# A change to a kernel

A Trainium2 kernel in Tile. Each change is traced through the code before it is run; then its result is given, and at the end why.

## The inputs

From the reference program:

~~~python
D_MODEL = 1024
BATCH = 1
SEQ = 512
DEPTH = 2
HEAD_DIM = 64
GROUP_HEADS = 4
GROUP_WIDTH = GROUP_HEADS * HEAD_DIM
N_GROUPS = 4
D_MIX = N_GROUPS * GROUP_WIDTH
NSA_HEADS = GROUP_HEADS
GDN_HEADS = GROUP_HEADS
MLSTM_HEADS = GROUP_HEADS
CMP_STRIDE = 16
CMP_BLOCK = 2 * CMP_STRIDE
CMP_HIDDEN = 256
SLC_BLOCK = 64
N_SLC = 16
N_LOCAL_SLC = 2
WINDOW = 512
Q_BLOCK = 128
FORCE = 1e6
N_BUCKETS = 32
MAX_DISTANCE = 128
SC_WIDTH = 3
GDN_CONV = 4
GDN_CHUNK = 64
MLSTM_CHUNK = 64
D_FF = 2816
N_SUBLAYERS = 3
EPS = 1e-6
D_IN = sum(s for _, s in IN_LAYOUT)
D_MIX_2 = D_MODEL
D_SGU = D_MIX_2 // 2
SGU_GROUPS = 4
SGU_GROUP_DIM = D_SGU // SGU_GROUPS
CHUNK = 128
D_ATTN = D_MIX_2 - D_SGU
N_HEADS = 4
HEAD_DIM_2 = D_ATTN // N_HEADS // 2
V_HEAD_DIM = 2 * HEAD_DIM_2
ROT_DIM = HEAD_DIM_2 // 4
ROPE_THETA = 500000.0
CONV_WIDTH = 3
D_IN_2 = 2 * D_SGU + 3 * D_ATTN
_first_inputs = second_inputs
_narrow_inputs = second_inputs
_drawn_inputs = setup_inputs
def setup_inputs(seed=0):
    out = dict(first_inputs(seed))
    for name, value in second_inputs(seed + 1).items():
        if name != "x":
            out[name + "_2"] = value
    return out
def setup_inputs(seed=0):
    import zlib
    import numpy as np
    out = dict(_drawn_inputs(seed))
    spreads = {}
    factors = {'q_norm_g': 8.0,
     'k_norm_g': 8.0,
     'gdn_norm_g': 8.0,
     'mlstm_norm_g': 8.0,
     'mix_norm_g': 2.828,
     'lambda_q1_2': 4.917,
     'lambda_k1_2': 3.483}
    for name, (base, spread) in spreads.items():
        noise = np.random.default_rng([zlib.crc32(name.encode()), seed]).standard_normal(out[name].shape)
        drawn = base * np.exp(spread * noise) if base else spread * noise
        out[name] = jnp.asarray(drawn.astype(out[name].dtype))
    for name, factor in factors.items():
        out[name] = (out[name] * factor).astype(out[name].dtype)
    return out
~~~

## The kernel

This version passes the check below. Parts that the changes do not touch are left out, as marked.

~~~python
import math
from contextlib import ExitStack
import numpy as np
import concourse.bass as bass
import concourse.tile as tile
from concourse import mybir
from concourse._compat import with_exitstack
F32 = mybir.dt.float32
R = mybir.dt.float32r
I32 = mybir.dt.int32
AF = mybir.ActivationFunctionType
ALU = mybir.AluOpType
AX = mybir.AxisListType
PSUM = bass.MemoryType.PSUM
L, T, D, F = 2, 512, 1024, 2816
NF = F // 128
HALVES = ((0, 12), (12, 22))
EPS = 1e-6
NEG = -1e30
NT = 55
LNEXP = "natural_log_exp_and_others"
SILU = "silu_and_others"
GELU = "gelu_apprx_tanh_and_others"
LAMBDA_INIT = [0.8 - 0.6 * float(np.exp(-0.3 * l)) for l in range(L)]
def _layout(parts):
    at, n = {}, 0
    for name, w in parts:
        at[name] = (n, w)
        n += w
    return at, n
COLS, NCOLS = _layout([
    ("norm_g", 48), ("ada_b", 144), ("b_in", 56), ("xb", 2), ("alog", 2), ("qn", 2), ("kn", 2),
    ("gdn_g", 2), ("ml_g", 2), ("mix_g", 8), ("sc_w", 12), ("gdn_w", 48), ("pos", 64), ("t5", 4),
    ("attn_n", 16), ("ffn_n", 16), ("fin_n", 8), ("sgu_g", 8), ("subln", 2), ("cw", 264), ("cb", 88),
    ("lam", 8),
])
CONST, NCONST = _layout([
    ("ident", 128), ("ones", 128), ("blk64", 128), ("negT", 128), ("posS", 128), ("m1", 128), ("m2", 128),
    ("m4", 128), ("m8", 128), ("m16", 128), ("m32", 128), ("cneg", 128), ("tril", 128), ("rot", 128),
    ("sgn", 1), ("invf", 1), ("sumq", 32), ("cmask", 128), ("sel", 8),
])
def _constants():
    c = np.zeros((128, NCONST), np.float32)
    def put(name, a):
        s, w = CONST[name]
        c[: a.shape[0], s : s + w] = a.reshape(a.shape[0], w)
    p = np.arange(128)[:, None]
    f = np.arange(128)[None, :]
    same = (p // 64) == (f // 64)
    put("ident", (p == f))
    put("ones", np.ones((128, 128)))
    put("blk64", same)
    put("negT", np.where(same & (f >= p), 0.0, NEG))
    put("posS", np.where(same & (f < p), 0.0, -NEG))
    put("m1", ((p // 2 == f // 2) & (p % 2 == 1) & (f % 2 == 0)))
    for s in (2, 4, 8, 16, 32):
        put(f"m{s}", ((p // (2 * s) == f // (2 * s)) & (f % (2 * s) >= s) & (p % (2 * s) < s)))
# ... lines 58 to 77 left out
    rows = np.arange(128)[:, None]
# ... lines 79 to 81 left out
def _onehot():
    i = np.arange(1024)
    r = 511 - i
    nn = np.maximum(r, 0)
    nf = np.maximum(nn, 1).astype(np.float32)
    large = 16 + (np.log(nf / np.float32(16)) / np.float32(math.log(8.0)) * np.float32(16)).astype(np.int32)
    b = np.where(nn < 16, nn, np.minimum(large, 31))
    o = np.zeros((33, 1024), np.float32)
    o[b, i] = (r >= 0)
    o[32, i] = (r < 0)
    return o
@with_exitstack
def body(ctx: ExitStack, tc: tile.TileContext, a, out, stages=None):
    nc = tc.nc
    V, S, P, PE = nc.vector, nc.scalar, nc.gpsimd, nc.tensor
    if stages is None:
        stages = []
# ... lines 99 to 103 left out
    SETS = {AF.Ln: LNEXP, AF.Exp: LNEXP, AF.Silu: SILU, AF.Sin: SILU, AF.Gelu_apprx_tanh: GELU}
    tab_now = {"set": None, "load": None, "uses": []}
    def after(ins, names):
        for n in names:
            tc.add_manual_dep(ins, n, mybir.DependencyInfo(mybir.DependencyClass.NoSync, mybir.DependencyReason.DATA),
                              reason="act table")
    def act(dst, src, f, **kw):
        s = SETS.get(f)
        if s is not None and s != tab_now["set"]:
            ld = S.preload_act_table_set(s)
            after(ld.ins, tab_now["uses"])
            tab_now.update(set=s, load=ld.ins.name, uses=[])
        r = S.activation(dst, src, f, **kw)
        if s is not None:
            after(r.ins, [tab_now["load"]])
            tab_now["uses"].append(r.ins.name)
        return r
    const = ctx.enter_context(tc.tile_pool(name="const", bufs=1))
    acts = ctx.enter_context(tc.tile_pool(name="acts", bufs=1))
    wraw = ctx.enter_context(tc.tile_pool(name="wraw", bufs=3))
    wsp = ctx.enter_context(tc.tile_pool(name="wsp", bufs=4))
    ps = ctx.enter_context(tc.tile_pool(name="ps", bufs=1, space=PSUM))
    def pt(name="p"):
        return ps.tile([128, 512], F32, name=name, tag="ps", bufs=8)
    def tt(name="t", dt=F32):
        return acts.tile([128, T], dt, name=name, tag="t", bufs=NT)
    x = acts.tile([128, 8, T], F32, name="x")
    nc.sync.dma_start(x[:, 0:4, :], a["x"][:, 0:4, :])
    nc.sync.dma_start(x[:, 4:8, :], a["x"][:, 4:8, :])
    cols = const.tile([128, NCOLS], F32, name="cols")
    nc.sync.dma_start(cols, a["cols"])
    cbc = wraw.tile([128, D], F32, name="cbc", tag="raw")
    nc.sync.dma_start(cbc, a["c"])
    cst = const.tile([128, NCONST], F32, name="cst")
    nc.sync.dma_start(cst, a["const"])
    def K(name):
        s, w = CONST[name]
        return cst[:, s : s + w]
    def C(name, i, n=1):
        s, _ = COLS[name]
        return cols[:, s + i : s + i + n]
    ident = K("ident")
    ones = K("ones")
    blk64 = K("blk64")
    eps = const.tile([128, 1], F32, name="eps")
    V.memset(eps, EPS)
    sel = const.tile([128, 8], R, name="sel")
    S.copy(sel, K("sel"))
    def sel_head(b, h):
        return sel[:, b * 4 + h : b * 4 + h + 1].to_broadcast([128, 128])
    selp = const.tile([128, 4, 2, 64], R, name="selp")
    S.copy(selp, K("sel").rearrange("p (a b) -> p a b", b=2)[:, :, :, None].to_broadcast([128, 4, 2, 64]))
    def sel_pair(b, p):
        return selp[:, 2 * b + p].rearrange("p a b -> p (a b)")
    cond = const.tile([128, D], F32, name="cond")
    act(cond, cbc, AF.Silu)
    mod = const.tile([128, 144], F32, name="mod")
    V.memset(mod, 0.0)
    gcol = const.tile([128, 8], F32, name="gcol")
    scol = const.tile([128, 8], F32, name="scol")
    gate = const.tile([128, 8], F32, name="gate")
    units = []
    def add_w(ap, subs):
        units.append((ap, subs))
    def add_ada(l, i):
        units.append((a["ada"][l, i], ("ada", l, i)))
    ada_l = [0, 0]
    def ada_until(l, n):
        while ada_l[l] < n:
            add_ada(l, ada_l[l])
            ada_l[l] += 1
    def plan_ffn(w13, w2, l, ada=None):
        k = 0
        for k0, k1 in HALVES:
            for f in range(k0, k1):
                add_w(w13[l, f], [(0, 1024), (1024, 1024)])
                if ada and ada_l[ada[0]] < ada[1]:
                    ada_until(ada[0], min(ada[1], ada_l[ada[0]] + ada[2]))
                k += 1
            n = (k1 - k0) // 2 * 128
            for d in range(8):
                add_w(w2[l, d][:, k0 * 128 : k1 * 128], [(0, n), (n, n)])
    need_ada = any(s in ("ffn1", "mix", "ffn2") for s, _ in stages)
    for st, l in stages:
        if st == "ffn1":
            ada_until(l, 8)
            plan_ffn(a["f1w13"], a["f1w2"], l, (l, 36, 1))
        if st == "mix":
            ada_until(l, 24)
            for u in range(14):
                add_w(a["w_in"][l, u], [(0, 1024), (1024, 1024)] if u not in (10, 13) else [(0, 1024)])
                if u == 4:
                    ada_until(l, 36)
# ... lines 197 to 214 left out
    RB = 3
    raws = {}
    state = {"u": 0, "s": 0}
    ready = []
    def load(i):
        if i < len(units):
            n = units[i][0].shape[1]
            t = wraw.tile([128, 2048], F32, name="raw", tag="raw")
            nc.sync.dma_start(t[:, :n], units[i][0])
            raws[i] = t
    def split_one():
        u = state["u"]
        if u >= len(units):
            return False
        subs = units[u][1]
        t = raws[u]
        if subs[0] == "ada":
            _, l, i = subs
            for j in range(2):
                k = l * 72 + 2 * i + j
                V.scalar_tensor_tensor(t[:, j * D : (j + 1) * D], t[:, j * D : (j + 1) * D], 1.0, cond, op0=ALU.mult, op1=ALU.mult,
                                       accum_out=mod[:, k : k + 1])
            done = True
        else:
            o, n = subs[state["s"]]
            w = wsp.tile([128, 2, 1024], R, name="w", tag="w")
            S.copy(w[:, 0, :n], t[:, o : o + n])
            V.tensor_sub(w[:, 1, :n], t[:, o : o + n], w[:, 0, :n].bitcast(F32))
            ready.append(w)
            state["s"] += 1
            done = state["s"] == len(subs)
        if done:
            state["s"] = 0
            state["u"] = u + 1
            del raws[u]
            load(u + RB)
        return True
    def pump(n=2):
        while len(ready) < n:
            if not split_one():
                break
    for i in range(RB):
        load(i)
    def next_w():
        pump(1)
        w = ready.pop(0)
        pump(2)
        return w[:, 0], w[:, 1]
    def mm3(o, w, c, rhs, k, start, stop):
        wh, wl = w
        ah, al = rhs[k]
        c = slice(c * 128, c * 128 + 128)
        PE.matmul(o, wh[:, c], ah, start=start, stop=False)
        PE.matmul(o, wh[:, c], al, start=False, stop=False)
        PE.matmul(o, wl[:, c], ah, start=False, stop=stop)
    def hilo(src, bias=None):
        hi, lo = tt("hi", R), tt("lo", R)
        if bias is None:
            S.copy(hi, src)
            V.tensor_sub(lo, src, hi.bitcast(F32))
        else:
            act(hi, src, AF.Identity, bias=bias)
            V.scalar_tensor_tensor(lo, src, bias, hi.bitcast(F32), op0=ALU.add, op1=ALU.subtract)
        return hi, lo
    sums = {}
    def sum_sq(d):
        if d == 0:
            sums["s"] = tt("ss")
            act(sums["s"], x[:, 0, :], AF.Square)
        else:
            q = tt("sq")
            act(q, x[:, d, :], AF.Square)
            V.tensor_add(sums["s"], sums["s"], q)
    def rstd_of(src_ps, n, dst):
        act(dst, src_ps, AF.Ln, bias=eps, scale=1.0 / n)
        act(dst, dst, AF.Exp, scale=-0.5)
    def x_rstd():
        p = pt()
        PE.matmul(p, ones, sums["s"], start=True, stop=True)
        r = tt("rstd")
        rstd_of(p, D, r)
        return r
    def make_h(gc, sc):
        r = x_rstd()
        h = []
        for d in range(8):
            u = tt("u")
            V.scalar_tensor_tensor(u, x[:, d, :], gc[:, d : d + 1], r, op0=ALU.mult, op1=ALU.mult)
            h.append(hilo(u, None if sc is None else sc[:, d : d + 1]))
        return h
    def adaln(l, s):
        m = mod[:, l * 72 + s * 24 :]
        b = C("ada_b", l * 72 + s * 24, 24)
        V.tensor_add(scol, m[:, 0:8], b[:, 0:8])
        V.scalar_tensor_tensor(gcol, m[:, 8:16], 1.0, b[:, 8:16], op0=ALU.add, op1=ALU.add)
        V.tensor_mul(gcol, gcol, C("norm_g", (l * 3 + s) * 8, 8))
        return make_h(gcol, scol)
    def set_gate(l, s, f):
        V.tensor_add(gate, mod[:, l * 72 + s * 24 + 16 : l * 72 + s * 24 + 24], C("ada_b", l * 72 + s * 24 + 16, 8))
        if f != 1.0:
            V.tensor_scalar(gate, gate, f, None, op0=ALU.mult)
    def x_add(p, d, gated):
        if gated:
            V.scalar_tensor_tensor(x[:, d, :], p, gate[:, d : d + 1], x[:, d, :], op0=ALU.mult, op1=ALU.add)
        else:
            V.tensor_add(x[:, d, :], p, x[:, d, :])
    def ffn(l, sub, gated):
        h = adaln(l, sub) if gated else make_h(C("ffn_n", l * 8, 8), None)
        for hi, (k0, k1) in enumerate(HALVES):
            nk = k1 - k0
            gs = []
            for f in range(k0, k1):
                pr = []
                if f == 0:
                    wa, wb = next_w(), next_w()
                    pr = [pt(), pt()]
                    for k in range(8):
                        mm3(pr[0], wa, k, h, k, k == 0, k == 7)
                        mm3(pr[1], wb, k, h, k, k == 0, k == 7)
                else:
                    for _ in range(2):
                        w = next_w()
                        p = pt()
                        for k in range(8):
                            mm3(p, w, k, h, k, k == 0, k == 7)
                        pr.append(p)
                if gated:
                    s = tt("s")
                    act(s, pr[0], AF.Silu)
                    V.tensor_mul(s, s, pr[1])
                else:
                    c = []
                    for j, p in enumerate(pr):
                        y = tt("cv")
                        m = j * NF + f
                        wc = lambda i: C("cw", (l * 3 + i) * 44 + m)
                        act(y, p, AF.Identity, bias=C("cb", l * 44 + m), scale=wc(2))
                        V.scalar_tensor_tensor(y[:, 1:], p[:, : T - 1], wc(1), y[:, 1:], op0=ALU.mult, op1=ALU.add)
                        V.scalar_tensor_tensor(y[:, 2:], p[:, : T - 2], wc(0), y[:, 2:], op0=ALU.mult, op1=ALU.add)
                        c.append(y)
                    s = tt("s")
                    act(s, c[0], AF.Silu)
                    V.tensor_mul(s, s, c[1])
                gs.append(hilo(s))
            if hi == 0 and gated:
                set_gate(l, sub, 0.5)
            for d in range(8):
                p = pt()
                for j in range(2):
                    w = next_w()
                    for i in range(nk // 2):
                        k = j * (nk // 2) + i
                        mm3(p, w, i, gs, k, k == 0, k == nk - 1)
                x_add(p, d, gated)
                if hi == 1:
                    sum_sq(d)
    def project(h):
        w = next_w()
        p = pt()
        for k in range(8):
            mm3(p, w, k, h, k, k == 0, k == 7)
        return p
    def tok_project(h, n):
        t = [pt() for _ in range(4)]
        for u in range(4):
            wh, wl = next_w()
            for j in range(2):
                k = 2 * u + j
                c = slice(j * n, j * n + n)
                for i in range(4):
                    q = slice(i * 128, i * 128 + 128)
                    PE.matmul(t[i][:, :n], h[k][0][:, q], wh[:, c], start=k == 0, stop=False)
                    PE.matmul(t[i][:, :n], h[k][1][:, q], wh[:, c], start=False, stop=False)
                    PE.matmul(t[i][:, :n], h[k][0][:, q], wl[:, c], start=False, stop=k == 7)
        return t
    def out_project(y, gated):
        for d in range(8):
            w = next_w()
            p = pt()
            for k in range(8):
                mm3(p, w, k, y, k, k == 0, k == 7)
            x_add(p, d, gated)
            sum_sq(d)
    t5 = {}
    def t5_prep():
        tb = const.tile([128, 4, 256], F32, name="tb")
        tcb = const.tile([128, 4, 4, 32], F32, name="tcb")
        P.memset(tcb, NEG)
        with tc.tile_pool(name="t5d", bufs=1, space=bass.MemoryType.DRAM) as dp:
            oh = [tt("oh"), tt("oh")]
            for j in range(2):
                nc.sync.dma_start(oh[j][0:33, :], a["onehot"][:, j * 512 : (j + 1) * 512])
            tab = const.tile([33, 4], F32, name="tab")
            V.memset(tab, NEG)
            V.tensor_copy(tab[0:32, :], C("t5", 0, 4)[0:32, :])
            for h in range(4):
                rep = tt("rep")
                V.tensor_copy(rep[0:33, 0:128], tab[:, h : h + 1].to_broadcast([33, 128]))
                dr = dp.tile([128, 1024], F32, name="dr", bufs=4)
                for j in range(2):
                    rv = tt("rv")
                    p = pt("pt5")
                    PE.matmul(p, rep[0:33, 0:128], oh[j][0:33, :], start=True, stop=True)
                    S.copy(rv, p)
                    nc.sync.dma_start(dr[:, j * 512 : (j + 1) * 512], rv)
                w = [tt("tw"), tt("tw")]
                for j in range(2):
                    nc.sync.dma_start(w[j][:, : (512, 384)[j]],
                                      bass.AP(tensor=dr.tensor, offset=dr.offset + 127 + j * 512,
                                              ap=[[1023, 128], [1, (512, 384)[j]]]))
                V.tensor_scalar(tb[:, h, :], w[0][:, 256:512], w[0][:, 0:1], None, op0=ALU.subtract)
                for i in range(4):
                    if True:
                        c = [415 - 128 * i + 16 * n for n in range(31)]
                        k = sum(v < 512 for v in c)
                        if k:
                            V.tensor_scalar(tcb[:, i, h, 0:k], w[0][:, c[0] : c[k - 1] + 1 : 16], w[0][:, 0:1], None,
                                            op0=ALU.subtract)
                        if k < 31:
                            V.tensor_scalar(tcb[:, i, h, k:31], w[1][:, c[k] - 512 : c[30] - 511 : 16], w[0][:, 0:1],
                                            None, op0=ALU.subtract)
        t5["tb"], t5["tc"] = tb, tcb
    def bcol(c, n):
        return c[:, :, None].to_broadcast([128, c.shape[1], n])
    def bmat(m, n):
        return m[:, None, :].to_broadcast([128, n, m.shape[1]])
    def v4(p):
        return p.rearrange("p (a b) -> p a b", a=4)
    def weave(gens):
        gens = [[g, n] for g, n in gens]
        while gens:
            for e in list(gens):
                for _ in range(e[1]):
                    try:
                        next(e[0])
                    except StopIteration:
                        gens.remove(e)
                        break
    def a2(t):
        return t.rearrange("p (a b) -> p a b", a=2)
    def head_out(src, gcol, mul, y, k0):
        for p in range(2):
            q = tt("hq")
            act(q, src[p], AF.Square)
            pr = pt()
            PE.matmul(pr, blk64, q, start=True, stop=True)
            r = tt("hr")
            rstd_of(pr, 64, r)
            V.scalar_tensor_tensor(r, src[p], gcol, r, op0=ALU.mult, op1=ALU.mult)
            V.tensor_mul(r, r, mul[p])
            y[k0 + p] = hilo(r)
    def pair_out(src, gcols, y, k0):
        pr = pt()
        for p in range(2):
            q = tt("hq")
            act(q, src[p], AF.Square)
            PE.matmul(pr, ones, q, start=p == 0, stop=p == 1)
        r = tt("hr")
        rstd_of(pr, 256, r)
        for p in range(2):
            q = tt("hq")
            V.scalar_tensor_tensor(q, src[p], gcols[:, p : p + 1], r, op0=ALU.mult, op1=ALU.mult)
            y[k0 + p] = hilo(q)
    def mix(l):
        h = adaln(l, 1)
        set_gate(l, 1, 1.0)
        have = {}
        y = [None] * 8
        bi = lambda m: C("b_in", l * 28 + m)
        def conv(dst, src, w, k):
            V.tensor_scalar(dst, src, w(k - 1), None, op0=ALU.mult)
            for i in range(k - 2, -1, -1):
                d = k - 1 - i
                V.scalar_tensor_tensor(dst[:, d:], src[:, : T - d], w(i), dst[:, d:], op0=ALU.mult, op1=ALU.add)
        def proj():
            w = next_w()
            p = pt()
            for k in range(8):
                mm3(p, w, k, h, k, k == 0, k == 7)
                if k == 3:
                    yield
            have["p"] = p
            yield
        def dense():
# ... lines 499 to 548 left out
            kb = const.tile([128, 2], F32, name="kb")
# ... lines 550 to 585 left out
        def rows():
            while "conv" not in have:
                yield
            scal = have["scal"]
            sg = const.tile([128, 4, 16], F32, name="sgate")
            p = pt()
# ... lines 592 to 606 left out
            mc = const.tile([128, 1], F32, name="mc")
# ... lines 608 to 611 left out
            G, B = slice(32, 36), slice(96, 100)
# ... lines 613 to 616 left out
            R4 = const.tile([128, 8], R, name="R4")
            for q in (R1, R2, R3, R4):
                P.memset(q.bitcast(F32), 0.0)
            def put(dst, src, o0, o1):
                S.copy(dst[o0 : o0 + 4, :], src)
                V.tensor_sub(dst[o1 : o1 + 4, :], src, dst[o0 : o0 + 4, :].bitcast(F32))
# ... lines 623 to 638 left out
            mp8 = const.tile([128, 8], F32, name="mp8")
# ... lines 640 to 646 left out
            wo = const.tile([128, 8], F32, name="wo")
# ... lines 648 to 658 left out
            tcol = const.tile([128, 4, 4, 4], F32, name="tcol")
            V.tensor_copy(tcol, p.rearrange("p (i q r) -> p i q r", i=4, q=4)[:, :, :, 0:4])
            gw = const.tile([128, 4, 8], F32, name="gw")
# ... lines 662 to 664 left out
            V.tensor_copy(gw, p[:, 0:32].rearrange("p (a b) -> p a b", a=4))
            have["rows"] = (R1, R2, R3, tcol, gw)
            yield
        def gdn():
            while "rows" not in have:
                yield
            cqkv = have["conv"]
            cq, ck, cv = cqkv[0:2], cqkv[2:4], cqkv[4:6]
            R1, R2, R3, tcol, gw = have["rows"]
            sg = have["sg"]
            for m in range(4):
# ... lines 676 to 683 left out
            def tile_gen(tt_):
# ... lines 685 to 689 left out
                X, DT = tt("gX"), tt("gDT")
                V.tensor_sub(v4(X), v4(p), bcol(tcol[:, tt_, 1, :], 128))
                P.tensor_add(v4(DT), v4(X), bmat(K("negT"), 4))
                act(DT, DT, AF.Exp)
                P.tensor_add(v4(X), v4(X), bmat(K("posS"), 4))
# ... lines 695 to 705 left out
                A, PT = X, DT
# ... lines 707 to 709 left out
                P.tensor_mul(v4(PT), v4(A), bmat(K("m1"), 4))
# ... lines 711 to 735 left out
                be = const.tile([128, 4], F32, name="be", bufs=2)
# ... lines 737 to 816 left out
        def mlstm():
# ... lines 818 to 833 left out
            for tl in range(4):
# ... lines 835 to 839 left out
                X = tt("mX")
                V.tensor_sub(v4(X), v4(p), bcol(tcol[:, tl, 3, :], 128))
                P.tensor_sub(v4(X), v4(X), bmat(K("negT"), 4))
# ... lines 843 to 906 left out
        def nsa():
# ... lines 908 to 911 left out
            gq = const.tile([128, 2], F32, name="gq")
# ... lines 913 to 1001 left out
            mx = const.tile([128, 16], F32, name="mx")
# ... lines 1003 to 1024 left out
            def soft(hd, br):
# ... lines 1026 to 1028 left out
                sm = const.tile([128, 8], F32, name="sm", bufs=2)
# ... lines 1030 to 1044 left out
            def transposed(pp):
                p0, p1, p2 = pt(), pt(), pt()
                dst = [p0, p1, p2[:, 0:256], p2[:, 256:384]]
                for j in range(4):
                    for i in range(j, 4):
                        PE.transpose(dst[j][:, (i - j) * 128 : (i - j) * 128 + 128], pp[i][:, j * 128 : j * 128 + 128],
                                     ident)
                t = [tt("pT") for _ in range(3)]
                S.copy(t[0], p0)
                V.tensor_copy(t[1][:, 0:384], p1[:, 0:384])
                S.copy(t[2][:, 0:384], p2[:, 0:384])
                return [t[0], t[1][:, 0:384], t[2][:, 0:256], t[2][:, 256:384]]
            def av(hd, br, pp, last):
                hs = slice(64 * (hd % 2), 64 * (hd % 2) + 64)
                pT = transposed(pp)
                for j in range(4):
                    PE.matmul(po[hd // 2][hs, j * 128 : 512], vt[j][:, 384 + br * 64 : 448 + br * 64], pT[j], start=False,
                              stop=last and j == 3, skip_group_check=True)
# ... lines 1063 to 1079 left out
            pair_out(ya, C("mix_g", l * 4, 2), y, 0)
        weave([(dense(), 1), (rows(), 1), (gdn(), 1), (mlstm(), 1), (nsa(), 1)])
        for k in range(8):
            assert y[k] is not None
        have.clear()
        out_project(y, True)
    rope = {}
    def rope_prep():
        C_, S_ = tt("ropec"), tt("ropes")
        pi = tt("pos", I32)
        nc.sync.dma_start(pi, a["pos"])
        ang = tt("ang")
        V.tensor_copy(ang, pi)
        V.tensor_scalar(ang, ang, K("invf"), None, op0=ALU.mult)
        magic = 12582912.0
        for dst, off, add in ((S_, 0.0, 0.0), (C_, 0.25, math.pi / 2)):
            k, r = tt("k"), tt("r")
            V.tensor_scalar(k, ang, 1.0 / (2 * math.pi), off, op0=ALU.mult, op1=ALU.add)
            V.tensor_scalar(k, k, magic, None, op0=ALU.add)
            V.tensor_scalar(k, k, magic, None, op0=ALU.subtract)
            c1, c2 = 6.28125, 0.0019350051879882812
            c3 = 2 * math.pi - c1 - c2
            V.scalar_tensor_tensor(r, k, -c1, ang, op0=ALU.mult, op1=ALU.add)
            V.scalar_tensor_tensor(r, k, -c2, r, op0=ALU.mult, op1=ALU.add)
            V.scalar_tensor_tensor(r, k, -c3, r, op0=ALU.mult, op1=ALU.add)
            if add:
                V.tensor_scalar(r, r, add, None, op0=ALU.add)
            V.tensor_scalar(r, r, 3.1415925, -3.1415925, op0=ALU.min, op1=ALU.max)
            act(dst, r, AF.Sin)
        rope["c"], rope["s"] = C_, S_
    def mix2(l):
        h = make_h(C("attn_n", l * 8, 8), None)
        y = [None] * 8
        if not rope:
            rope_prep()
        lamt = const.tile([128, 8], F32, name="lamt")
        V.tensor_mul(lamt[:, 0:2], C("lam", l * 4, 2), C("lam", l * 4 + 2, 2))
# ... lines 1117 to 1119 left out
        V.tensor_sub(lamt[:, 4:5], lamt[:, 3:4], lamt[:, 2:3])
        V.tensor_scalar(lamt[:, 4:5], lamt[:, 4:5], -LAMBDA_INIT[l], None, op0=ALU.add)
        V.tensor_scalar(lamt[:, 5:6], C("subln", l), 1.0 - LAMBDA_INIT[l], None, op0=ALU.mult)
        u, vg = [], []
        for m in range(4):
            p = project(h)
            u.append(tt("gu"))
            act(u[m], p, AF.Gelu_apprx_tanh)
        tp = tok_project(h, 512)
        ssv = const.tile([128, 4, 4], F32, name="ssv")
# ... lines 1130 to 1138 left out
        ws, bs = tt("ws"), tt("bs")
# ... lines 1140 to 1175 left out
        def soft(hd):
            b = [tt("pp") for _ in range(6)]
            pp = [[b[j + 2][:, 384:512], b[j + 4][:, 0:256], b[j + 2][:, 0:384], b[j]] for j in range(2)]
            sm = const.tile([128, 16], F32, name="sm2", bufs=2)
# ... lines 1180 to 1197 left out
        def av(hd, pp):
            p0, p1, p2 = pt(), pt(), pt()
            dst = [p0, p1, p2[:, 0:256], p2[:, 256:384]]
            for j in range(4):
                for i in range(j, 4):
                    PE.transpose(dst[j][:, (i - j) * 128 : (i - j) * 128 + 128], pp[i][:, j * 128 : j * 128 + 128], ident)
            t = [tt("pT") for _ in range(3)]
            S.copy(t[0], p0)
            V.tensor_copy(t[1][:, 0:384], p1[:, 0:384])
            S.copy(t[2][:, 0:384], p2[:, 0:384])
            pT = [t[0], t[1][:, 0:384], t[2][:, 0:256], t[2][:, 256:384]]
            po = pt("po")
            for j in range(4):
                PE.matmul(po[:, j * 128 : 512], va[j][:, hd * 128 : hd * 128 + 128], pT[j], start=j == 0, stop=j == 3,
                          skip_group_check=True)
            q, r = tt("sq"), tt("rr")
            act(q, po, AF.Square)
            pr = pt()
            PE.matmul(pr, ones, q, start=True, stop=True)
            rstd_of(pr, 128, r)
            V.scalar_tensor_tensor(r, po, lamt[:, 5:6], r, op0=ALU.mult, op1=ALU.mult)
            y[4 + hd] = hilo(r)
# ... lines 1220 to 1226 left out
        out_project(y, False)
    for d in range(8):
        sum_sq(d)
    if need_ada:
        pump(2)
    if any(s == "mix" for s, _ in stages):
        t5_prep()
    for st, l in stages:
        if st == "ffn1":
            ffn(l, 0, True)
        if st == "ffn2":
            ffn(l, 2, True)
        if st == "cffn":
            ffn(l, 0, False)
        if st == "mix":
            mix(l)
        if st == "mix2":
            mix2(l)
        if st == "final":
            r = x_rstd()
            for d in range(8):
                u = tt("u")
                V.scalar_tensor_tensor(u, x[:, d, :], C("fin_n", d), r, op0=ALU.mult, op1=ALU.mult)
                nc.sync.dma_start(out[:, d, :], u)
    if stages[-1][0] != "final":
        for d in range(8):
            nc.sync.dma_start(out[:, d, :], x[:, d, :])
def _col(v):
    return np.asarray(v).reshape(-1, 128).T
def _tile_w(w):
    k, m = w.shape
    return w.reshape(k // 128, 128, m // 128, 128).transpose(2, 1, 0, 3)
def _pack(i):
# ... lines 1260 to 1264 left out
    def put(t, r, src):
        idx[t * 128 + r : t * 128 + r + len(src)] = src
# ... lines 1267 to 1298 left out
    def up(w):
        t = _tile_w(w).reshape(2, NF, 128, 1024)
        return t.transpose(1, 2, 0, 3).reshape(NF, 128, 2048)
    def down(w):
        return _tile_w(w).reshape(8, 128, F)
# ... lines 1304 to 1324 left out
    def pc(name, a):
        s, w = COLS[name]
        c[: a.shape[0], s : s + w] = a.reshape(a.shape[0], w)
# ... lines 1328 to 1330 left out
    xb, al = z((128, L), f32), z((128, L), f32)
# ... lines 1332 to 1336 left out
    for n, s in (("qn", "q_norm_g"), ("kn", "k_norm_g"), ("gdn_g", "gdn_norm_g"), ("ml_g", "mlstm_norm_g")):
        pc(n, np.tile(i[s].T, (2, 1)))
# ... lines 1339 to 1341 left out
    pc("pos", np.tile(i["cmp_pos"].transpose(2, 0, 1).reshape(64, 64), (2, 1)))
# ... lines 1343 to 1354 left out
def kernel(**inputs):
# ... lines 1356 to 1360 left out
    for k, v in arrays.items():
        feed[f"in_{k}_dram"] = v
        args[k] = nc.dram_tensor(f"in_{k}_dram", v.shape, mybir.dt.from_np(v.dtype), kind="ExternalInput").ap()
    out = nc.dram_tensor("out_0_dram", (128, 8, T), F32, kind="ExternalOutput").ap()
# ... lines 1365 to 1370 left out
~~~

## The check

Each version is built for the chip and then run in the instruction-level simulator with its race detector on. The run must end, and the outputs must be finite and agree with the reference within bounds. A version can fail by a data race, a semaphore race, a deadlock, NaN or inf, wrong values, a read of memory that it has not written, or a refusal by the build. The simulator fills memory that was never written with NaN and refuses most reads of bytes that still belong to an earlier tile. Tile gives a tile its slot at its first write; tiles of one tag take their slots in the order in which the code first writes them, while other ready work may be reordered; a deadlock over slots is found when the kernel is built.

## Change 1, to the kernel above

~~~diff
--- before.py
+++ after.py
@@ -17,7 +17,11 @@
 HALVES = ((0, 12), (12, 22))
 EPS = 1e-6
 NEG = -1e30
-NT = 55
+NT = 51
+WB = 5
+PD = 3
+FULL = slice(0, T)
+SPLIT = (slice(0, T // 2), slice(T // 2, T))
 LNEXP = "natural_log_exp_and_others"
 SILU = "silu_and_others"
 GELU = "gelu_apprx_tanh_and_others"
@@ -35,7 +39,7 @@
     ("lam", 8),
 ])
 CONST, NCONST = _layout([
-    ("ident", 128), ("ones", 128), ("blk64", 128), ("negT", 128), ("posS", 128), ("m1", 128), ("m2", 128),
+    ("ident", 128), ("blk64", 128), ("negT", 128), ("posS", 128), ("m1", 128), ("m2", 128),
     ("m4", 128), ("m8", 128), ("m16", 128), ("m32", 128), ("cneg", 128), ("tril", 128), ("rot", 128),
     ("sgn", 1), ("invf", 1), ("sumq", 32), ("cmask", 128), ("sel", 8),
 ])
@@ -48,7 +52,6 @@
     f = np.arange(128)[None, :]
     same = (p // 64) == (f // 64)
     put("ident", (p == f))
-    put("ones", np.ones((128, 128)))
     put("blk64", same)
     put("negT", np.where(same & (f >= p), 0.0, NEG))
     put("posS", np.where(same & (f < p), 0.0, -NEG))
@@ -121,21 +124,20 @@
     const = ctx.enter_context(tc.tile_pool(name="const", bufs=1))
     acts = ctx.enter_context(tc.tile_pool(name="acts", bufs=1))
     wraw = ctx.enter_context(tc.tile_pool(name="wraw", bufs=3))
-    wsp = ctx.enter_context(tc.tile_pool(name="wsp", bufs=4))
+    wsp = ctx.enter_context(tc.tile_pool(name="wsp", bufs=WB))
     ps = ctx.enter_context(tc.tile_pool(name="ps", bufs=1, space=PSUM))
     def pt(name="p"):
-        return ps.tile([128, 512], F32, name=name, tag="ps", bufs=8)
+        return ps.tile([128, 512], F32, name=name, tag="ps", bufs=8 - PD)
+    def pd(name="p"):
+        return ps.tile([128, 512], F32, name=name, tag="pd", bufs=PD)
     def tt(name="t", dt=F32):
         return acts.tile([128, T], dt, name=name, tag="t", bufs=NT)
     x = acts.tile([128, 8, T], F32, name="x")
-    nc.sync.dma_start(x[:, 0:4, :], a["x"][:, 0:4, :])
-    nc.sync.dma_start(x[:, 4:8, :], a["x"][:, 4:8, :])
+    cbc = [tt("cbc"), tt("cbc")]
+    for j in range(2):
+        nc.sync.dma_start(cbc[j], a["c"][:, j * T : j * T + T])
     cols = const.tile([128, NCOLS], F32, name="cols")
-    nc.sync.dma_start(cols, a["cols"])
-    cbc = wraw.tile([128, D], F32, name="cbc", tag="raw")
-    nc.sync.dma_start(cbc, a["c"])
     cst = const.tile([128, NCONST], F32, name="cst")
-    nc.sync.dma_start(cst, a["const"])
     def K(name):
         s, w = CONST[name]
         return cst[:, s : s + w]
@@ -143,20 +145,27 @@
         s, _ = COLS[name]
         return cols[:, s + i : s + i + n]
     ident = K("ident")
-    ones = K("ones")
     blk64 = K("blk64")
+    ones = const.tile([128, 128], F32, name="ones")
+    V.memset(ones, 1.0)
     eps = const.tile([128, 1], F32, name="eps")
     V.memset(eps, EPS)
     sel = const.tile([128, 8], R, name="sel")
-    S.copy(sel, K("sel"))
     def sel_head(b, h):
         return sel[:, b * 4 + h : b * 4 + h + 1].to_broadcast([128, 128])
     selp = const.tile([128, 4, 2, 64], R, name="selp")
-    S.copy(selp, K("sel").rearrange("p (a b) -> p a b", b=2)[:, :, :, None].to_broadcast([128, 4, 2, 64]))
+    def load_const():
+        if "const" not in have:
+            have["const"] = True
+            nc.sync.dma_start(cst, a["const"])
+            S.copy(sel, K("sel"))
+            S.copy(selp, K("sel").rearrange("p (a b) -> p a b", b=2)[:, :, :, None].to_broadcast([128, 4, 2, 64]))
     def sel_pair(b, p):
         return selp[:, 2 * b + p].rearrange("p a b -> p (a b)")
     cond = const.tile([128, D], F32, name="cond")
-    act(cond, cbc, AF.Silu)
+    for j in range(2):
+        act(cond[:, j * T : j * T + T], cbc[j], AF.Silu)
+    have = {}
     mod = const.tile([128, 144], F32, name="mod")
     V.memset(mod, 0.0)
     gcol = const.tile([128, 8], F32, name="gcol")
@@ -176,16 +185,25 @@
         k = 0
         for k0, k1 in HALVES:
             for f in range(k0, k1):
-                add_w(w13[l, f], [(0, 1024), (1024, 1024)])
+                if f > 1 or len(units) != 10 or stages[0][0] != "ffn1":
+                    add_w(w13[l, f], [(0, 1024), (1024, 1024)])
                 if ada and ada_l[ada[0]] < ada[1]:
                     ada_until(ada[0], min(ada[1], ada_l[ada[0]] + ada[2]))
                 k += 1
             n = (k1 - k0) // 2 * 128
             for d in range(8):
                 add_w(w2[l, d][:, k0 * 128 : k1 * 128], [(0, n), (n, n)])
-    need_ada = any(s in ("ffn1", "mix", "ffn2") for s, _ in stages)
+                if ada and k0 and d < 6 and ada_l[ada[0]] < ada[1]:
+                    ada_until(ada[0], ada_l[ada[0]] + 1)
     for st, l in stages:
         if st == "ffn1":
+            if stages[0] == (st, l):
+                for j in range(4):
+                    add_ada(l, j)
+                    add_ada(l, 4 + j)
+                    if j < 2:
+                        add_w(a["f1w13"][l, j], [(0, 1024), (1024, 1024)])
+                ada_l[l] = 8
             ada_until(l, 8)
             plan_ffn(a["f1w13"], a["f1w2"], l, (l, 36, 1))
         if st == "mix":
@@ -253,20 +271,25 @@
         while len(ready) < n:
             if not split_one():
                 break
-    for i in range(RB):
+    for i in range(2):
         load(i)
-    def next_w():
+    for j in range(4):
+        nc.sync.dma_start(x[:, 2 * j : 2 * j + 2, :], a["x"][:, 2 * j : 2 * j + 2, :])
+    nc.sync.dma_start(cols, a["cols"])
+    for i in range(2, RB):
+        load(i)
+    def next_w(held=1):
         pump(1)
         w = ready.pop(0)
-        pump(2)
+        pump(min(2, WB - held))
         return w[:, 0], w[:, 1]
-    def mm3(o, w, c, rhs, k, start, stop):
+    def mm3(o, w, c, rhs, k, start, stop, sl=FULL):
         wh, wl = w
         ah, al = rhs[k]
         c = slice(c * 128, c * 128 + 128)
-        PE.matmul(o, wh[:, c], ah, start=start, stop=False)
-        PE.matmul(o, wh[:, c], al, start=False, stop=False)
-        PE.matmul(o, wl[:, c], ah, start=False, stop=stop)
+        PE.matmul(o[:, sl], wh[:, c], ah[:, sl], start=start, stop=False)
+        PE.matmul(o[:, sl], wh[:, c], al[:, sl], start=False, stop=False)
+        PE.matmul(o[:, sl], wl[:, c], ah[:, sl], start=False, stop=stop)
     def hilo(src, bias=None):
         hi, lo = tt("hi", R), tt("lo", R)
         if bias is None:
@@ -277,64 +300,143 @@
             V.scalar_tensor_tensor(lo, src, bias, hi.bitcast(F32), op0=ALU.add, op1=ALU.subtract)
         return hi, lo
     sums = {}
-    def sum_sq(d):
+    def sum_sq(d, sl=FULL):
         if d == 0:
             sums["s"] = tt("ss")
             act(sums["s"], x[:, 0, :], AF.Square)
         else:
             q = tt("sq")
-            act(q, x[:, d, :], AF.Square)
-            V.tensor_add(sums["s"], sums["s"], q)
+            act(q[:, sl], x[:, d, sl], AF.Square)
+            V.tensor_add(sums["s"][:, sl], sums["s"][:, sl], q[:, sl])
     def rstd_of(src_ps, n, dst):
         act(dst, src_ps, AF.Ln, bias=eps, scale=1.0 / n)
         act(dst, dst, AF.Exp, scale=-0.5)
-    def x_rstd():
+    def x_rstd(sl):
         p = pt()
-        PE.matmul(p, ones, sums["s"], start=True, stop=True)
+        PE.matmul(p[:, sl], ones, sums["s"][:, sl], start=True, stop=True)
         r = tt("rstd")
-        rstd_of(p, D, r)
+        rstd_of(p[:, sl], D, r[:, sl])
         return r
-    def make_h(gc, sc):
-        r = x_rstd()
-        h = []
-        for d in range(8):
-            u = tt("u")
-            V.scalar_tensor_tensor(u, x[:, d, :], gc[:, d : d + 1], r, op0=ALU.mult, op1=ALU.mult)
-            h.append(hilo(u, None if sc is None else sc[:, d : d + 1]))
-        return h
-    def adaln(l, s):
+    def scale_shift(l, s, c=slice(0, 8)):
         m = mod[:, l * 72 + s * 24 :]
         b = C("ada_b", l * 72 + s * 24, 24)
-        V.tensor_add(scol, m[:, 0:8], b[:, 0:8])
-        V.scalar_tensor_tensor(gcol, m[:, 8:16], 1.0, b[:, 8:16], op0=ALU.add, op1=ALU.add)
-        V.tensor_mul(gcol, gcol, C("norm_g", (l * 3 + s) * 8, 8))
-        return make_h(gcol, scol)
+        c2 = slice(c.start + 8, c.stop + 8)
+        V.tensor_add(scol[:, c], m[:, c], b[:, c])
+        V.scalar_tensor_tensor(gcol[:, c], m[:, c2], 1.0, b[:, c2], op0=ALU.add, op1=ALU.add)
+        V.tensor_mul(gcol[:, c], gcol[:, c], C("norm_g", (l * 3 + s) * 8, 8)[:, c])
+    def norm_begin(st, l):
+        nm = {"h": [(tt("hi", R), tt("lo", R)) for _ in range(0 if st in ("final", "raw") else 8)], "sc": None}
+        s = {"ffn1": 0, "mix": 1, "ffn2": 2}.get(st)
+        if s is not None:
+            scale_shift(l, s)
+            nm["gc"], nm["sc"] = gcol, scol
+        else:
+            nm["gc"] = None if st == "raw" else C("fin_n", 0, 8) if st == "final" else C("attn_n" if st == "mix2" else "ffn_n", l * 8, 8)
+        return nm
+    def h_part(nm, r, k, u, sl):
+        V.scalar_tensor_tensor(u, x[:, k, sl], nm["gc"][:, k : k + 1], r[:, sl], op0=ALU.mult, op1=ALU.mult)
+        hi, lo = nm["h"][k]
+        if nm["sc"] is None:
+            S.copy(hi[:, sl], u)
+            V.tensor_sub(lo[:, sl], u, hi[:, sl].bitcast(F32))
+        else:
+            b = nm["sc"][:, k : k + 1]
+            act(hi[:, sl], u, AF.Identity, bias=b)
+            V.scalar_tensor_tensor(lo[:, sl], u, b, hi[:, sl].bitcast(F32), op0=ALU.add, op1=ALU.subtract)
+    def norm_part(nm, sl):
+        r = x_rstd(sl) if nm["gc"] is not None else None
+        if not nm["h"]:
+            for k in range(8):
+                if r is not None:
+                    V.scalar_tensor_tensor(x[:, k, sl], x[:, k, sl], nm["gc"][:, k : k + 1], r[:, sl], op0=ALU.mult, op1=ALU.mult)
+                if k % 2:
+                    nc.sync.dma_start(out[:, k - 1 : k + 1, sl], x[:, k - 1 : k + 1, sl])
+            return
+        for k in range(8):
+            if k % 2 == 0:
+                u = tt("u")
+            h_part(nm, r, k, u[:, SPLIT[k % 2]], sl)
+    def first_norm(st, l):
+        for d in range(8):
+            sum_sq(d)
+        if st != "ffn1":
+            pump(2)
+            nm = norm_begin(st, l)
+            for sl in SPLIT:
+                norm_part(nm, sl)
+            return nm["h"]
+        r = x_rstd(FULL)
+        nm = {"h": [], "gc": gcol, "sc": scol}
+        for j in range(4):
+            while state["u"] < (2, 5, 8, 10)[j]:
+                split_one()
+            scale_shift(l, 0, slice(2 * j, 2 * j + 2))
+            for k in (2 * j, 2 * j + 1):
+                nm["h"].append((tt("hi", R), tt("lo", R)))
+                h_part(nm, r, k, tt("u"), FULL)
+        return nm["h"]
     def set_gate(l, s, f):
         V.tensor_add(gate, mod[:, l * 72 + s * 24 + 16 : l * 72 + s * 24 + 24], C("ada_b", l * 72 + s * 24 + 16, 8))
         if f != 1.0:
             V.tensor_scalar(gate, gate, f, None, op0=ALU.mult)
-    def x_add(p, d, gated):
+    def x_add(p, d, gated, sl=FULL):
         if gated:
-            V.scalar_tensor_tensor(x[:, d, :], p, gate[:, d : d + 1], x[:, d, :], op0=ALU.mult, op1=ALU.add)
+            V.scalar_tensor_tensor(x[:, d, sl], p[:, sl], gate[:, d : d + 1], x[:, d, sl], op0=ALU.mult, op1=ALU.add)
         else:
-            V.tensor_add(x[:, d, :], p, x[:, d, :])
-    def ffn(l, sub, gated):
-        h = adaln(l, sub) if gated else make_h(C("ffn_n", l * 8, 8), None)
+            V.tensor_add(x[:, d, sl], p[:, sl], x[:, d, sl])
+    def out_phase(nw, nk, rhs, gated, nxt):
+        def mms(p, ws, sl):
+            for j, w in enumerate(ws):
+                for i in range(nk // nw):
+                    k = j * (nk // nw) + i
+                    mm3(p, w, i, rhs, k, k == 0, k == nk - 1, sl)
+        for d in range(8 if nxt is None else 6):
+            p = pd()
+            mms(p, [next_w(j + 1) for j in range(nw)], FULL)
+            x_add(p, d, gated)
+            if nxt is not None:
+                sum_sq(d)
+        if nxt is None:
+            return None
+        ws = [[next_w(d * nw + j + 1) for j in range(nw)] for d in range(2)]
+        p = [pd(), pd()]
+        nm = norm_begin(*nxt)
+        for sl in SPLIT:
+            for d in range(2):
+                mms(p[d], ws[d], sl)
+                x_add(p[d], 6 + d, gated, sl)
+                sum_sq(6 + d, sl)
+            norm_part(nm, sl)
+        return nm["h"]
+    def two(h):
+        w = [next_w(1), next_w(2)]
+        p = [pd(), pd()]
+        for sl in SPLIT:
+            for k in range(8):
+                for j in range(2):
+                    mm3(p[j], w[j], k, h, k, k == 0, k == 7, sl)
+        return p
+    def ffn(l, sub, gated, h, nxt, first, hook):
         for hi, (k0, k1) in enumerate(HALVES):
             nk = k1 - k0
             gs = []
+            early = []
             for f in range(k0, k1):
-                pr = []
-                if f == 0:
-                    wa, wb = next_w(), next_w()
-                    pr = [pt(), pt()]
+                if first and f == 0:
+                    ws = [next_w(j + 1) for j in range(4)]
+                    early = [pt() for _ in range(4)]
                     for k in range(8):
-                        mm3(pr[0], wa, k, h, k, k == 0, k == 7)
-                        mm3(pr[1], wb, k, h, k, k == 0, k == 7)
+                        for j in range(4):
+                            mm3(early[j], ws[j], k, h, k, k == 0, k == 7)
+                if early:
+                    pr, early = early[:2], early[2:]
+                elif f == 0:
+                    pr = two(h)
                 else:
+                    pr = []
                     for _ in range(2):
                         w = next_w()
-                        p = pt()
+                        p = pd()
                         for k in range(8):
                             mm3(p, w, k, h, k, k == 0, k == 7)
                         pr.append(p)
@@ -356,21 +458,17 @@
                     act(s, c[0], AF.Silu)
                     V.tensor_mul(s, s, c[1])
                 gs.append(hilo(s))
-            if hi == 0 and gated:
-                set_gate(l, sub, 0.5)
-            for d in range(8):
-                p = pt()
-                for j in range(2):
-                    w = next_w()
-                    for i in range(nk // 2):
-                        k = j * (nk // 2) + i
-                        mm3(p, w, i, gs, k, k == 0, k == nk - 1)
-                x_add(p, d, gated)
-                if hi == 1:
-                    sum_sq(d)
+            if hi == 0:
+                if gated:
+                    set_gate(l, sub, 0.5)
+                out_phase(2, nk, gs, gated, None)
+                hook()
+            else:
+                h = None
+                return out_phase(2, nk, gs, gated, nxt)
     def project(h):
         w = next_w()
-        p = pt()
+        p = pd()
         for k in range(8):
             mm3(p, w, k, h, k, k == 0, k == 7)
         return p
@@ -387,14 +485,6 @@
                     PE.matmul(t[i][:, :n], h[k][1][:, q], wh[:, c], start=False, stop=False)
                     PE.matmul(t[i][:, :n], h[k][0][:, q], wl[:, c], start=False, stop=k == 7)
         return t
-    def out_project(y, gated):
-        for d in range(8):
-            w = next_w()
-            p = pt()
-            for k in range(8):
-                mm3(p, w, k, y, k, k == 0, k == 7)
-            x_add(p, d, gated)
-            sum_sq(d)
     t5 = {}
     def t5_prep():
         tb = const.tile([128, 4, 256], F32, name="tb")
@@ -475,10 +565,10 @@
             q = tt("hq")
             V.scalar_tensor_tensor(q, src[p], gcols[:, p : p + 1], r, op0=ALU.mult, op1=ALU.mult)
             y[k0 + p] = hilo(q)
-    def mix(l):
-        h = adaln(l, 1)
+    def mix(l, h, nxt):
         set_gate(l, 1, 1.0)
         have = {}
+        pre = two(h)
         y = [None] * 8
         bi = lambda m: C("b_in", l * 28 + m)
         def conv(dst, src, w, k):
@@ -487,8 +577,12 @@
                 d = k - 1 - i
                 V.scalar_tensor_tensor(dst[:, d:], src[:, : T - d], w(i), dst[:, d:], op0=ALU.mult, op1=ALU.add)
         def proj():
+            if pre:
+                have["p"] = pre.pop(0)
+                yield
+                return
             w = next_w()
-            p = pt()
+            p = pd()
             for k in range(8):
                 mm3(p, w, k, h, k, k == 0, k == 7)
                 if k == 3:
@@ -584,7 +678,7 @@
             pair_out(yb, C("mix_g", l * 4 + 2, 2), y, 2)
             yield
         def rows():
-            while "conv" not in have:
+            while "scal" not in have:
                 yield
             scal = have["scal"]
             sg = const.tile([128, 4, 16], F32, name="sgate")
@@ -666,7 +760,7 @@
             have["rows"] = (R1, R2, R3, tcol, gw)
             yield
         def gdn():
-            while "rows" not in have:
+            while "rows" not in have or "conv" not in have:
                 yield
             cqkv = have["conv"]
             cq, ck, cv = cqkv[0:2], cqkv[2:4], cqkv[4:6]
@@ -1082,7 +1176,8 @@
         for k in range(8):
             assert y[k] is not None
         have.clear()
-        out_project(y, True)
+        h = None
+        return out_phase(1, 8, y, True, nxt)
     rope = {}
     def rope_prep():
         C_, S_ = tt("ropec"), tt("ropes")
@@ -1107,8 +1202,8 @@
             V.tensor_scalar(r, r, 3.1415925, -3.1415925, op0=ALU.min, op1=ALU.max)
             act(dst, r, AF.Sin)
         rope["c"], rope["s"] = C_, S_
-    def mix2(l):
-        h = make_h(C("attn_n", l * 8, 8), None)
+    def mix2(l, h, nxt):
+        pre = two(h)
         y = [None] * 8
         if not rope:
             rope_prep()
@@ -1122,7 +1217,7 @@
         V.tensor_scalar(lamt[:, 5:6], C("subln", l), 1.0 - LAMBDA_INIT[l], None, op0=ALU.mult)
         u, vg = [], []
         for m in range(4):
-            p = project(h)
+            p = pre.pop(0) if pre else project(h)
             u.append(tt("gu"))
             act(u[m], p, AF.Gelu_apprx_tanh)
         tp = tok_project(h, 512)
@@ -1224,33 +1319,33 @@
                 av(*prev)
             prev = (hd, pp)
         av(*prev)
-        out_project(y, False)
-    for d in range(8):
-        sum_sq(d)
-    if need_ada:
-        pump(2)
-    if any(s == "mix" for s, _ in stages):
-        t5_prep()
-    for st, l in stages:
+        return out_phase(1, 8, y, False, nxt)
+    fm, fl = stages[0]
+    lead = fm == "ffn1"
+    h = first_norm(fm, fl)
+    if not lead:
+        load_const()
+    def hook(i):
+        if i == 0 and lead:
+            load_const()
+        if (i == 0 and lead or i < 0 and not lead) and any(s == "mix" for s, _ in stages):
+            t5_prep()
+        if i + 1 < len(stages) and stages[i + 1][0] == "mix2" and not rope:
+            rope_prep()
+    hook(-1)
+    for i, (st, l) in enumerate(stages):
+        nxt = stages[i + 1] if i + 1 < len(stages) else ("raw", 0)
+        hk = lambda i=i: hook(i)
         if st == "ffn1":
-            ffn(l, 0, True)
+            h = ffn(l, 0, True, h, nxt, lead and i == 0, hk)
         if st == "ffn2":
-            ffn(l, 2, True)
+            h = ffn(l, 2, True, h, nxt, False, hk)
         if st == "cffn":
-            ffn(l, 0, False)
+            h = ffn(l, 0, False, h, nxt, False, hk)
         if st == "mix":
-            mix(l)
+            h = mix(l, h, nxt)
         if st == "mix2":
-            mix2(l)
-        if st == "final":
-            r = x_rstd()
-            for d in range(8):
-                u = tt("u")
-                V.scalar_tensor_tensor(u, x[:, d, :], C("fin_n", d), r, op0=ALU.mult, op1=ALU.mult)
-                nc.sync.dma_start(out[:, d, :], u)
-    if stages[-1][0] != "final":
-        for d in range(8):
-            nc.sync.dma_start(out[:, d, :], x[:, d, :])
+            h = mix2(l, h, nxt)
 def _col(v):
     return np.asarray(v).reshape(-1, 128).T
 def _tile_w(w):
~~~

### Trace

1. The diff, in order:
- Constants: `NT` 55 to 51, `WB = 5`, `PD = 3`, `SPLIT` halves 0:256 and 256:512. `ones` leaves `cst` and becomes its own memset tile.
- Pools: `wsp` gets 5 buffers. The 8 PSUM banks become 5 of tag `ps` and 3 of tag `pd`.
- Loads: `cbc` moves to two tiles of tag `t`. The x and cols loads move after the first two weight loads, and the cst load moves into `load_const`.
- Unit plan: a lead block of 10 units when `ffn1` comes first, a skip condition in `plan_ffn`, and ada units added behind the `w2` units.
- `next_w(held)`, and column slices for `mm3`, `sum_sq`, `x_rstd` and `x_add`.
- `norm_begin`, `norm_part`, `first_norm`, `out_phase`, `two`, a rewritten `ffn`.
- `mix` and `mix2` take `h` and `nxt`; `rows` and `gdn` waits change; a new driver with `hook`.

2. Space. `t` loses 4 tiles of 2048 B (8192 B). `wsp` gains one tile of 2 × 1024 × 4 = 8192 B. `cst` loses 512 B and `ones` takes 512 B. The sum is unchanged. PSUM stays at 5 + 3 = 8 banks.

3. Moved constants. Is anything read before its write? `ones` is written by `V.memset(ones, 1.0)` before `x_rstd` uses it. `cols` is loaded before `first_norm`, so `C(...)` is served. `cst` is loaded by `load_const`, which for a lead start runs at `hook(0)`, after half 0 of the first ffn. The printed ffn code before that uses `ones`, `eps`, `cols` and `mod`, none of it in `cst`. `have = {}` is bound before the first call of `load_const`. This closes.

4. Half-bank accumulation. In `two`, `for sl in SPLIT` is the outer loop, so columns 0:256 run k = 0..7 to `stop` before columns 256:512 issue their `start`. The Trainium skill's PSUM page says a first matmul clears the written-bits of the whole bank but not the data, and half 0 never accumulates again. In `out_phase`, `x_add` on half 0 shares a bank with the matmuls on half 1; they belong to one tile, and Tile serializes same-bank accesses of two engines within a tensor. No collision follows.

5. Partial tiles. `x_rstd(sl)` writes `r[:, sl]` only, and `h_part` reads `r[:, sl]`. `u[:, SPLIT[k % 2]]` is 256 wide, as is `x[:, k, sl]`. `hi` and `lo` get both halves before `two` or `mm3` reads them over full width. `sums["s"]` is written in full at d = 0, and the half adds for 6 and 7 precede the same half's `x_rstd`. This closes.

6. The unit plan for a start with `ffn1`. The loop adds, for j = 0: ada 0, ada 4, w13[0]; j = 1: ada 1, ada 5, w13[1]; j = 2: ada 2, ada 6; j = 3: ada 3, ada 7. That is 3 + 3 + 2 + 2 = 10 units, and `(2, 5, 8, 10)` in `first_norm` agrees. `ada_l[l] = 8`, so `ada_until(l, 8)` adds nothing.

7. Does `plan_ffn` skip both w13[0] and w13[1]? The line is `if f > 1 or len(units) != 10 or stages[0][0] != "ffn1"`.
- f = 0: `len(units)` is 10, so all three terms are false and the add is skipped. Then `ada_l` = 8 < 36, and `ada_until(l, min(36, 9))` appends ada 8. `len(units)` is now 11.
- f = 1: `f > 1` is false, but `11 != 10` is true, so w13[0, 1] is added a second time.
- f = 2: `f > 1` adds w13[2] as usual.

The condition is evaluated anew per f and the list grows between the two tests. One surplus unit of two sub-tiles therefore enters the stream.

8. Does the consumer take that surplus? `first_norm` splits units until `state["u"]` is 10, leaving four ready tiles: w13[0] and w13[1], two halves each. `ffn` with `first` takes exactly four for `early` and serves f = 0 and f = 1 from them. At f = 2 the two `next_w()` calls receive the duplicate w13[1]. From there f takes the weights of f − 1: f = 3 gets w13[2], and f = 11 gets w13[10]. Nothing drops a tile.

9. Following the shift into `w2`. Half 0 has nk = 12, and its `w2` subs have n = 6 × 128 = 768 columns. `out_phase(2, 12, ...)` at d = 0 takes w13[11]'s two tiles, whose 1024 columns are all written; it reads i = 0..5, columns 0..767, so this gives wrong numbers only. d = 1 takes `w2` d = 0, and d = 7 takes `w2` d = 6. The two tiles of `w2` d = 7 remain.

10. Half 1 begins at f = 12. The `else` branch takes `next_w()` and runs `for k in range(8): mm3(p, w, k, ...)`, which reads `wh[:, 768:896]` at k = 6 and `wh[:, 896:1024]` at k = 7. That tile is `w2` d = 7, for which `split_one` wrote only `w[:, 0, :768]` and `w[:, 1, :768]`. Columns 768..1023 were not written under this tile. Its slot is one of 5 rotating slots, and w13 tiles of 1024 columns passed through all of them earlier, so those bytes still belong to an earlier tile. The read is refused in either case: there is no write of them by this tile on any schedule.

11. Is a lead start certain? The stage list is built in left-out lines. The block 6 plan, `lead = fm == "ffn1"` and the `early` path exist only for it, and sublayer 0 of the gated block is `ffn1`. Another first stage would avoid step 7; `stages[0][0] != "ffn1"` would then add everything.

12. Remaining places. `next_w(4)` holds 4 and pumps min(2, 1) = 1, so 5 `wsp` slots suffice. With `nw = 2`, holding 4 at the last two d also fits. `early` holds 4 of 5 `ps` banks, and `two` 2 of 3 `pd` banks. For the adaLN sums, the ffn1 plan reaches 8 + 22 + 6 = 36 ada units by `w2` d = 5, before `norm_begin` for `mix` needs units 12..19. In `ffn` half 1, gs is 20 tiles and the new h is 16, inside 51 once the old h's readers are done. Bank use inside `dense`, `gdn`, `mlstm` and part of `nsa` is left out, so five `ps` banks cannot be checked there.

13. Weighing. The duplicate of w13[0, 1] is fixed in the plan on every schedule. It first yields wrong products at f = 2, but these are finite and only an output comparison would show them. At f = 12 of the same ffn it becomes a read of weight columns that the tile never wrote, which stops the run before any comparison. A slot deadlock in the hidden mixer code is possible but rests on nothing printed. The forecast is a refused read of unwritten or stale weight bytes, with wrong values as the alternative.

Verdict before the run: it reads memory that it has not written, or goes out of bounds (chance of passing: 4 in 100).

### Result

The version read memory that it had not written, or went out of bounds.

~~~text
RuntimeError: Attempt to read data for sbuf tensor w_1386 (id: 172) accessed memory that's potentially conflicting with
  - w_1020 (line 258, id: 145)
~~~

## Trying a fix

Steps 7, 9 and 10 found this fault. `w_1386` (id 172) is likely the 768-column tile read past column 767. `w_1020` (line 258, id 145) is the older `wsp` tile whose bytes remain there. The plan must test the length once, before ada 8 is appended.

~~~diff
--- before.py
+++ after.py
@@ -184,7 +184,8 @@
     def plan_ffn(w13, w2, l, ada=None):
         k = 0
+        planned = 2 if len(units) == 10 and stages[0][0] == "ffn1" else 0
         for k0, k1 in HALVES:
             for f in range(k0, k1):
-                if f > 1 or len(units) != 10 or stages[0][0] != "ffn1":
+                if f >= planned:
                     add_w(w13[l, f], [(0, 1024), (1024, 1024)])
                 if ada and ada_l[ada[0]] < ada[1]:
~~~

With `planned` fixed at 2, the lead plan skips f = 0 and f = 1, so f = 2 receives its own weights and each 768-column tile meets a loop over six blocks. The 36 ada units remain, and no tile or byte is added. The main risk is a second fault in the mixers, where five `ps` banks and 51 `t` slots meet left-out code. The printed counts all fit. Chance of passing: 85 in 100.

The patched version passed the check.

The run confirms that the duplicate comes from the repeated length test: with `planned` set once before the loops, the check passes. It does not show at which f the old read was refused, and the patched version was not run on a chip. The patch cures the fault, adds no order and gives up no part of the change. The 768-column tiles named in the forecast belong to half 0. No other place needs mending.

## Why change 1 failed

The rule that decides the case is the stated check: the simulator refuses most reads of bytes that still belong to an earlier tile, and the matmul's read of its weights here is one of them. Before the change `add_w(w13[l, f], ...)` ran once for every f, with no condition, and `ffn` took two tiles for every f, so plan and consumer agreed. A chip would be harmed: the code multiplies by the wrong weights from f = 2 on (not run).

The trace in hindsight. Step 7 decided it, by testing the condition at f = 0 and f = 1 with 10 and 11 units. Steps 8 to 10 carried the shift to the 768-column tile. Step 11 rested on the left-out stage list; the failure and the repair fit `ffn1` being first. Step 12 left the five `ps` banks in the hidden mixer lines open; the patched version settles that the build finds no deadlock there. The message does not confirm f = 12 itself.

To carry over. When a plan loop skips units on a test of the plan list's length, run that test for each trip with the appends made between trips, and count planned tiles against the `next_w()` calls that consume them.
